# Gated convolution mixer, causal attention and two feed-forward blocks with norms

A Trainium2 kernel in raw Bass, and a series of changes to it. Each change is traced through the code, then its result is given.

The sync queue streams weight slots into the six places of `raw`. The scalar engine copies each slot into a float32r high part, and the vector engine subtracts that part to form the low part. The tensor engine accumulates high-by-high, high-by-low and low-by-high products into the PSUM banks `pair` and `acc`, while the scalar and vector engines evacuate them, apply gates, taps and gains and split the results again. GpSimd builds the identity and the mask, computes the inverse roots and takes a few elementwise steps, half of one slot's low part among them. Semaphore counts order the work: the `landed` family for loads, `w_hi_ready` and `w_lo_ready` for splits, and `slot_done` for finished slots.

## The inputs

The reference program's inputs, by name, type and shape:

~~~text
x: float32 [1, 256, 1024]
norm_mix: float32 [2, 1024]
norm_ffn: float32 [2, 1024]
ffn_w_up: float32 [2, 1024, 5632]
ffn_conv: float32 [2, 3, 2816]
ffn_conv_b: float32 [2, 2816]
ffn_w_down: float32 [2, 2816, 1024]
a_w_in: float32 [1, 1024, 3072]
a_conv: float32 [1, 3, 1024]
a_w_out: float32 [1, 1024, 1024]
kv_norm: float32 [1024]
w_kv: float32 [1024, 2048]
b_w_q: float32 [1, 1024, 1024]
b_w_o: float32 [1, 1024, 1024]
final_norm: float32 [1024]
~~~

## The kernel

This version passes the check below. Parts that the changes do not touch are left out, as marked.

~~~python
from contextlib import ExitStack
import concourse.bass as bass
from concourse import mybir
F32 = mybir.dt.float32
F32R = mybir.dt.float32r
ALU = mybir.AluOpType
ACT = mybir.ActivationFunctionType
AX_X = mybir.AxisListType.X
P = 128
EPS = 1e-6
RAW = 6
SPLIT = 3
MASKED = -1e30
def slot_order(D, F):
    units = F // 256
    order = []
    for i in range(D // 256):
        order += [("a_w_in", 0, D + 256 * i, False), ("a_w_in", 0, 2 * D + 256 * i, False)]
    order += [("a_w_in", 0, 256 * i, False) for i in range(D // 256)]
    order += [("a_w_out", 0, 256 * i, True) for i in range(D // 256)]
    def ffn(l):
        pieces = []
# ... lines 23 to 33 left out
def build(nc, x, x_columns, weights, params, norm_ffn, final_norm, out, F, TAPS):
    _, S, D = x.shape
    KD = D // P
    NH = D // P
    UNITS = F // (2 * P)
    FT = F // P
    COLS = KD * 256
    SCALE = float(P) ** -0.5
    SLOPE = [2.0 ** (-8.0 * (h + 1) / NH) for h in range(NH)]
    assert S == 2 * P and D == 1024 and UNITS * 2 * P == F and COLS == 2 * D and UNITS % 4 == 3
    A_IN, A_B, A_OUT = 0, KD, KD + KD // 2
    FFN = [A_OUT + KD // 2, 0]
# ... lines 46 to 49 left out
    SLOTS = FFN[1] + 3 * UNITS
    assert tuple(weights.shape) == (SLOTS, P, COLS)
    LOOPED = 4
    TURN = 3 * LOOPED
    TURNS = (UNITS - 3) // LOOPED
    assert TURN % RAW == 0 and TURN % SPLIT == 0
    AHEAD = [FFN[0] + 1, V0 + 1, FFN[1] + 1]
    SPARE = SPLIT
# ... lines 58 to 80 left out
    def gate_slot(l, j):
        return FFN[l] + (2 * j if j < 2 else 3 * j - 2)
    def after(n, turn, step):
        return n if turn is None else n + step * turn
    x_rows = x[0].rearrange("(t p) n -> p t n", p=P)
    out_rows = out[0].rearrange("(t p) n -> p t n", p=P)
    with ExitStack() as ctx:
        def sb(name, shape, dt=F32):
            return ctx.enter_context(nc.sbuf_tensor(name, shape, dt))
        def sem(name):
            return ctx.enter_context(nc.semaphore(name))
# ... lines 92 to 138 left out
        pair = [ctx.enter_context(nc.psum_tensor(f"pair{i}", [P, 2, 512], F32)) for i in range(2)]
        acc = [[ctx.enter_context(nc.psum_tensor(f"acc{t}{h}", [P, 512], F32)) for h in range(2)] for t in range(2)]
# ... lines 141 to 235 left out
        tail_scaled = sem("tail_scaled")
        def split_slot(s):
            return wgt[:, 0, place(s), :], wgt[:, 1, place(s), :]
        STAT = [0, 1, 2, 2, 3, 4]
        GAIN = {1: norm_ffn[0], 4: norm_ffn[1], 5: final_norm}
        HID = [hA, hA, hA, hB, hA]
        LAST = [A_OUT + KD // 2 - 1, FFN[0] + 3 * UNITS - 1, O0 + KD // 2 - 1, FFN[1] + 3 * UNITS - 1]
        GAINED = [1, 4, 5]
        def hidden(n, t, h):
            return step4(n - 1, t, h)
        def turned(n, t, h):
            return hidden(n if n < 3 else n - 1, t, h)
        def by_feature(t, h):
            return normed[:, t, 512 * h:512 * h + 512].rearrange("p (k n) -> p k n", k=4)
        def step4(n, t, h):
            return 4 * n + 2 * t + h + 1
        def a_turn(i, b):
            return 2 * i + b + 1
        def f_turn(l, j, b):
            return 2 * (l * (UNITS - 1) + j - 1) + b + 1
        def head_bank(h):
            return pair[0][:, h % 2, :] if h >= NH - 2 else acc[h // 2 % 2][h % 2][:]
        TAIL = 640
        late = [pair[g][:, 0, 0:256] for g in range(2)]
        def split_kq(part, i):
            return part[:, i // 2 % 2, i % 2, :].rearrange("p (e n) -> p e n", e=2)
        block = ctx.enter_context(nc.Block())
        @block.sync
        def _(sp):
            def load(s):
                if s >= RAW:
                    sp.wait_ge(w_lo_ready, s - RAW + 1)
                if s == AHEAD[2] + RAW:
                    sp.wait_ge(ahead_rest, 1)
                sp.dma_start(raw[:, s % RAW, :], weights[s]).then_inc(landed[s % RAW], 16)
            def load_half(s, g, landing):
                part = slice(g * COLS // 2, (g + 1) * COLS // 2)
                sp.dma_start(raw[:, s, part], weights[s, :, part]).then_inc(landing, 16)
            def x_part(q):
                part = slice(KD + D // 2 * q if q else 0, KD + D // 2 * (q + 1))
                sp.dma_start(begin[:, part], x_columns[:, part]).then_inc(x_T_in[q], 16)
            def quarter(s, q):
                part = slice(q * COLS // 4, (q + 1) * COLS // 4)
                landing = landed[s] if q == 3 else (first_landed, second_landed)[s][q]
                sp.dma_start(raw[:, s, part], weights[s, :, part]).then_inc(landing, 16)
            def x_tile(t):
                sp.dma_start(xs[:, t, :], x_rows[:, t, :]).then_inc(x_in[t], 16)
            for q in range(2):
                x_part(q)
                quarter(0, q)
                quarter(1, q)
            for q in (2, 3):
                x_part(q)
                quarter(0, q)
            for q in (2, 3):
                quarter(1, q)
            load_half(2, 0, third_landed)
            x_tile(0)
            load_half(2, 1, landed[2])
            x_tile(1)
            sp.dma_start(par[:], params).then_inc(par_in, 16)
            load_half(3, 0, fourth_landed)
            load_half(3, 1, landed[3])
            for s in range(4, SLOTS):
                load(s)
            for h in range(2):
                sp.wait_ge(normed_ready, hidden(5, 0, h))
                sp.dma_start(out_rows[:, 0, 512 * h:512 * h + 512],
                             normed[:, 0, 512 * h:512 * h + 512]).then_inc(stored, 16)
            sp.wait_ge(tail_scaled, 1)
            sp.dma_start(out_rows[:, 1, 0:TAIL], normed[:, 1, 0:TAIL]).then_inc(stored, 16)
            sp.wait_ge(stored, 64)
        @block.gpsimd
        def _(pool):
            def root(z, t):
                pool.wait_ge(ms_full, 2 * z + t + 1)
                pool.tensor_tensor(rstd[:, t:t + 1], msq[:, t, 1:2], minus_half[:], ALU.pow).then_inc(rstd_ready, 1)
            pool.memset(ident[:], 0.0).then_inc(zeroed, 1)
            pool.memset(minus_half[:], -0.5).then_inc(zeroed, 1)
            pool.wait_ge(zeroed, 2)
            pool.affine_select(out=ident[:], in_=ident[:], compare_op=ALU.not_equal, fill=1.0, base=0,
                               pattern=[[-1, P]], channel_multiplier=1).then_inc(consts, 1)
            pool.wait_ge(inv_all_ready, 1)
            for i in range(KD // 2):
                pool.wait_ge(a_sum, a_turn(i, 0))
                c = a_whole[:, 0]
                pool.tensor_tensor(c, c, inv_all.unsqueeze(1).to_broadcast([P, 2, S]), ALU.mult).then_inc(c_scaled, 1)
            for t in range(2):
                root(0, t)
            pool.wait_ge(c_scaled, KD // 2)
            pool.iota(dist[:, 0:128], pattern=[[1, 128]], base=0, channel_multiplier=-1,
                      allow_small_or_imprecise_dtypes=True).then_inc(zeroed, 1)
            pool.iota(dist[:, 128:384], pattern=[[1, 256]], base=-P, channel_multiplier=-1,
                      allow_small_or_imprecise_dtypes=True).then_inc(zeroed, 1)
            pool.wait_ge(zeroed, 4)
            pool.affine_select(out=dist[:, 0:128], in_=dist[:, 0:128], compare_op=ALU.is_ge, fill=MASKED, base=0,
                               pattern=[[-1, 128]], channel_multiplier=1).then_inc(consts, 1)
            pool.affine_select(out=dist[:, 128:384], in_=dist[:, 128:384], compare_op=ALU.is_ge, fill=MASKED, base=P,
                               pattern=[[-1, 256]], channel_multiplier=1).then_inc(consts, 1)
            for z in range(1, 5):
                if z == 3:
                    pool.wait_ge(ahead_hi, 3)
                    whi, wlo = [w[:, COLS // 2:] for w in split_slot(AHEAD[2])]
                    pool.tensor_tensor(wlo, raw[:, AHEAD[2] % RAW, COLS // 2:], whi.bitcast(F32),
                                       ALU.subtract).then_inc(ahead_rest, 1)
                root(z, 0)
                root(z, 1)
        @block.scalar
        def _(act):
            def hi(s, turn=None):
                act.wait_ge(landed[s % RAW], after(16 * (s // RAW + 1), turn, 16 * (TURN // RAW)))
                if s >= SPLIT:
                    act.wait_ge(slot_done, after(before(s) + 1, turn, TURN))
                act.activation(split_slot(s)[0], raw[:, s % RAW, :], ACT.Copy).then_inc(w_hi_ready, 2 if s + 1 in AHEAD else 1)
            def hi_ahead(o):
                s = AHEAD[o]
                act.wait_ge(landed[s % RAW], 16 * (s // RAW + 1))
                if o == 2:
                    act.wait_ge(slot_done, O0)
                act.activation(split_slot(s)[0], raw[:, s % RAW, :], ACT.Copy).then_inc(ahead_hi, 1)
            def square(z, t, h):
                part = xs[:, t, 512 * h:512 * h + 512]
                if z:
                    act.wait_ge(x_new, step4(z - 1, t, h))
                    spare = acc[t][h][:]
                else:
                    act.wait_ge(x_in[t], 16)
                    spare = acc[t][h][:]
                act.activation(spare, part, ACT.Square, accum_out=sumsq[:, t, h:h + 1]).then_inc(squared, 1)
            def start_hi(k):
                act.wait_ge(x_T_in[k // 2], 16)
                act.activation(hA[:, 0, k, :], x_T0[:, k, :], ACT.Copy, scale=g_par[:, k:k + 1]).then_inc(start_hi_ready, 1)
            def h_hi(n, t, h):
                if n == 2:
                    act.wait_ge(kv_scaled, 2 * t + h + 1)
                elif n == 3:
                    act.wait_ge(normed_ready, hidden(3, t, h))
                else:
                    act.wait_ge(x_T, turned(n, t, h))
                part = by_feature(t, h) if n in (2, 3) else tr[h].rearrange("p (k n) -> p k n", k=4)
                act.activation(HID[n][:, 0, 4 * h:4 * h + 4, P * t:P * t + P], part, ACT.Copy).then_inc(h_hi_ready, 1)
            def load_gain(n):
                if n > 1:
# ... lines 379 to 396 left out
            def shared_boundary():
# ... lines 398 to 405 left out
                act.wait_ge(x_new, step4(1, 1, 1))
                act.activation(normed[:, 1, 512:], xs[:, 1, 512:], ACT.Copy, scale=rstd[:, 1:2]).then_inc(late_normed, 1)
                for h in range(2):
                    h_hi(2, 1, h)
            def copy_opening(s, t, o, r):
                if t:
                    act.wait_ge(slot_done, s + 2)
                else:
                    act.wait_ge(rows_done, r)
                act.activation(opening[:, t, :], by_rows[t], ACT.Copy).then_inc(opening_copied, 1)
            def tap_zero(l, j, gate, turn=None):
                g = glu[:, j % 2]
# ... lines 418 to 423 left out
            def silu(U, j, turn=None):
                g = glu[:, j % 2]
                act.wait_ge(conv_op, after(4 * U + 4, turn, 4 * LOOPED))
                act.activation(g, g, ACT.Silu).then_inc(silu_done, 1)
            def acts(U, j, turn=None):
                act.wait_ge(act_full, after(U + 1, turn, LOOPED))
                act.activation(act_hi[:, j % 4], glu[:, j % 2], ACT.Copy).then_inc(act_hi_ready, 1)
            def unit(l, j, turn=None):
                s, U = gate_slot(l, j), l * UNITS + j
                if j >= 3:
                    hi(s + 2, turn)
                act.wait_ge(slot_done, after(s + 1, turn, TURN))
                if U:
                    act.wait_ge(conv_op, after(4 * U, turn, 4 * LOOPED))
                act.activation(whole[:, 0], cross[0], ACT.Copy).then_inc(f_cross, 1)
                hi(s + 3, turn)
                act.wait_ge(f_sum, after(f_turn(l, j, 0), turn, 2 * LOOPED))
                tap_zero(l, j, whole[:, 0], turn)
                silu(U, j, turn)
                act.wait_ge(slot_done, after(s + 2, turn, TURN))
                act.wait_ge(act_full, after(U, turn, LOOPED))
                act.activation(whole[:, 1], cross[1], ACT.Copy).then_inc(f_cross, 1)
                hi(s + 4, turn)
                acts(U, j, turn)
# ... lines 448 to 471 left out
            def kq_copy(i):
                act.wait_ge(slot_done, KQ0 + i + 1)
                if i >= 2:
                    act.wait_ge(kq_lo_ready, i - 1)
                else:
                    act.wait_ge(h_lo_ready, hidden(3, 1, i))
                act.activation(whole[:, i % 2], cross[i % 2], ACT.Copy).then_inc(kq_cross, 1)
            def kq(i):
                act.wait_ge(kq_sum, i + 1)
                act.activation(kq_first[:, i // 2 % 2, i % 2], whole[:, i % 2, :, 0:P], ACT.Copy).then_inc(kq_full_ready, 1)
                tok = slice(P if i % 2 else 0, S)
                act.activation(split_kq(kq_hi, i)[:, :, tok], whole[:, i % 2, :, tok], ACT.Copy).then_inc(kq_hi_ready, 1)
            def v(q, t):
                if t:
                    act.wait_ge(slot_done, V0 + 2 * q + 2)
                else:
                    act.wait_ge(rows_done, 2 + q)
                dst = (v_hi, v_own)[t]
                act.activation(dst[:, 512 * q:512 * q + 512], by_rows[t], ACT.Copy).then_inc(v_hi_ready, 1)
            def first_pieces_hi():
                act.wait_ge(first_landed[0], 16)
                for k in range(2):
                    part = slice(256 * k, 256 * k + 256)
                    act.activation(split_slot(0)[0][:, part], raw[:, 0, part], ACT.Copy).then_inc(first_hi if k else first_piece, 1)
            def quarter_hi(s, q):
                act.wait_ge(landed[s] if q == 3 else (first_landed, second_landed)[s][q], 16)
                part = slice(q * COLS // 4, (q + 1) * COLS // 4)
                act.activation(split_slot(s)[0][:, part], raw[:, s, part],
                               ACT.Copy).then_inc(w_hi_ready if q == 3 else (first_hi, second_hi)[s], 1)
            def half_hi(s, g):
                act.wait_ge(landed[s] if g else (third_landed, fourth_landed)[s - 2], 16)
                part = slice(g * COLS // 2, (g + 1) * COLS // 2)
                act.activation(split_slot(s)[0][:, part], raw[:, s, part],
                               ACT.Copy).then_inc(w_hi_ready if g else (third_hi, fourth_hi)[s - 2], 1)
            act.wait_ge(warmed, 1)
            act.activation(mx[:, 0, :], warm_tile[:, 0:2], ACT.Copy).then_inc(table_loaded, 1)
            start_hi(0)
            start_hi(1)
            first_pieces_hi()
            quarter_hi(1, 0)
            start_hi(2)
            start_hi(3)
            for s in range(2):
                quarter_hi(s, 1)
            for q in (2, 3):
                start_hi(2 * q)
                start_hi(2 * q + 1)
                quarter_hi(0, q)
            for q in (2, 3):
                quarter_hi(1, q)
            def mixer_cross(i, b):
                if i < KD // 2:
                    act.wait_ge(slot_done, A_IN + 2 * i + b + 1)
                    if i:
                        act.wait_ge(*((a_conv_done, 2 * i) if b else (cx_ready, i)))
                else:
                    act.wait_ge(slot_done, A_B + 2 * (i - KD // 2) + b + 1)
                    k = 2 * (i - KD // 2) + b
                    act.wait_ge(*((gated, k - 1) if k >= 2 else (a_conv_done, KD) if k else (cx_ready, KD // 2)))
                act.activation(a_whole[:, b], cross[b], ACT.Copy).then_inc(a_cross, 1)
            mixer_cross(0, 0)
            half_hi(2, 0)
            square(0, 0, 0)
            square(0, 0, 1)
            half_hi(2, 1)
            mixer_cross(0, 1)
            square(0, 1, 0)
            square(0, 1, 1)
            half_hi(3, 0)
            half_hi(3, 1)
            act.wait_ge(inv_T, 1)
            act.activation(inv_all, acc[0][0][:, 0:S], ACT.Copy).then_inc(inv_all_ready, 1)
            hi(4)
            for i in range(1, KD // 2):
                mixer_cross(i, 0)
                hi(2 * i + 3)
                mixer_cross(i, 1)
                hi(2 * i + 4)
            def mixed(i):
                act.wait_ge(gated, i + 1)
                act.activation(mix_hi[:, 2 * i:2 * i + 2, :], conv_out[:, 2 * i:2 * i + 2, :],
                               ACT.Copy).then_inc(mix_hi_ready, 1)
            for k in range(KD // 2):
                mixer_cross(KD // 2 + k // 2, k % 2)
# ... lines 556 to 585 left out
            def heads_probs(p):
                for e in range(2):
                    act.wait_ge(probs_T, 2 * p + e + 1)
                    bank = head_bank(2 * p + e)
                    act.activation(pt_own[:, e, :], bank[:, 256:384], ACT.Copy).then_inc(pt_own_ready, 1)
                    act.activation(pt_hi[:, e, :], bank[:, 0:256], ACT.Copy).then_inc(pt_hi_ready, 1)
            def heads_mixed(p):
                for e in range(2):
                    act.wait_ge(heads_out, 2 * p + e + 1)
                    act.activation(mix_hi[:, 2 * p + e, :], head_bank(2 * p + e)[:, 0:256], ACT.Copy).then_inc(mix_hi_ready, 1)
            for p in range(NH // 2 - 1):
                kq_copy(2 * p + 2)
# ... lines 598 to 617 left out
            def last_boundary():
                def scale_first(h):
                    cols = slice(512 * h, 512 * h + 512)
                    act.wait_ge(gained, step4(GAINED.index(5), 0, h))
                    act.activation(normed[:, 0, cols], normed[:, 0, cols], ACT.Copy, scale=rstd[:, 0:1]).then_inc(normed_ready, 1)
                for h in range(2):
                    square(4, 0, h)
# ... lines 625 to 627 left out
                def square_late(g):
                    act.activation(acc[1][1][:, 256 * g:256 * g + 256], late[g], ACT.Square, scale=float(D) ** -0.5,
                                   accum_out=tail_sq[:, g:g + 1]).then_inc(tail_squared, 1)
                act.wait_ge(tail_done, 1)
                square_late(0)
                scale_first(1)
                act.wait_ge(slot_done, LAST[3] + 1)
                square_late(1)
                act.wait_ge(rstd_ready, 10)
                act.wait_ge(gained, step4(GAINED.index(5), 1, 2))
                act.activation(normed[:, 1, TAIL:], normed[:, 1, TAIL:], ACT.Copy, scale=rstd[:, 1:2]).then_inc(tail_normed, 1)
                act.wait_ge(tail_normed, 1)
                act.dma_start(out_rows[:, 1, TAIL:], normed[:, 1, TAIL:]).then_inc(stored, 16)
            last_boundary()
        @block.vector
        def _(dve):
            def lo(s, turn=None):
                dve.wait_ge(w_hi_ready, after(s + 1, turn, TURN))
                whi, wlo = split_slot(s)
                dve.tensor_tensor(wlo, raw[:, s % RAW, :], whi.bitcast(F32),
                                  ALU.subtract).then_inc(w_lo_ready, 2 if s + 1 in AHEAD else 1)
# ... lines 649 to 654 left out
            def lo_ahead(o):
                dve.wait_ge(ahead_hi, o + 1)
                cols = slice(0, COLS // 2 if o == 2 else COLS)
                whi, wlo = [w[:, cols] for w in split_slot(AHEAD[o])]
                dve.tensor_tensor(wlo, raw[:, AHEAD[o] % RAW, cols], whi.bitcast(F32), ALU.subtract).then_inc(ahead_lo, 1)
# ... lines 660 to 675 left out
            def apply_gain(n, t, h):
                dve.wait_ge(gain_in, 16 * (GAINED.index(n) + 1))
                dve.wait_ge(x_new, step4(STAT[n] - 1, t, h))
                cols = slice(512 * h, 512 * h + 512)
                dve.tensor_tensor(normed[:, t, cols], xs[:, t, cols], gain[:, cols], ALU.mult).then_inc(gained, 1)
# ... lines 681 to 752 left out
            def glued(l, j, up, turn=None):
                U, g = l * UNITS + j, glu[:, j % 2]
                dve.wait_ge(silu_done, after(U + 1, turn, LOOPED))
                dve.tensor_tensor(g, g, up, ALU.mult).then_inc(act_full, 1)
            def acts(l, j, turn=None):
                U, g = l * UNITS + j, glu[:, j % 2]
                dve.wait_ge(act_hi_ready, after(U + 1, turn, LOOPED))
                dve.tensor_tensor(act_lo[:, j % 4], g, act_hi[:, j % 4].bitcast(F32),
                                  ALU.subtract).then_inc(act_lo_ready, 1)
            def unit(l, j, turn=None):
# ... lines 763 to 768 left out
                taps(l, j, whole[:, 0], turn)
                dve.wait_ge(f_cross, after(f_turn(l, j, 1), turn, 2 * LOOPED))
                dve.tensor_tensor(whole[:, 1], whole[:, 1], main[1], ALU.add).then_inc(f_sum, 1)
                dve.wait_ge(f_sum, after(f_turn(l, j, 1), turn, 2 * LOOPED))
                glued(l, j, whole[:, 1], turn)
                lo(s + 4, turn)
                acts(l, j, turn)
            def ffn(l):
# ... lines 777 to 789 left out
                if l == 0:
                    lo_ahead(1)
                    lo(V0)
            def a_whole_sum(i, b):
                dve.wait_ge(a_cross, a_turn(i, b))
                dve.tensor_tensor(a_whole[:, b], a_whole[:, b], main[b], ALU.add).then_inc(a_sum, 1)
            c_all, cx = a_whole[:, 0], a_whole[:, 1]
            def c_times_x(i):
                dve.wait_ge(a_sum, a_turn(i, 1))
                dve.wait_ge(c_scaled, i + 1)
                dve.tensor_tensor(cx, c_all, cx, ALU.mult).then_inc(cx_ready, 1)
            def conv_taps(i, halves=(0, 1)):
                dve.wait_ge(cx_ready, i + 1)
                for e in halves:
                    f = 2 * i + e
                    tap = [a_par[:, c * KD + f:c * KD + f + 1] for c in range(TAPS)]
                    dve.tensor_scalar(conv_out[:, f, :], cx[:, e, :], tap[2], None, ALU.mult).then_inc(a_conv_op, 1)
                    dve.wait_ge(a_conv_op, 2 * f + 1)
                    dve.scalar_tensor_tensor(out=conv_out[:, f, 1:S], in0=cx[:, e, 0:S - 1], scalar=tap[1],
                                             in1=conv_out[:, f, 1:S], op0=ALU.mult, op1=ALU.add).then_inc(a_conv_op, 1)
                    dve.wait_ge(a_conv_op, 2 * f + 2)
                    dve.scalar_tensor_tensor(out=conv_out[:, f, 2:S], in0=cx[:, e, 0:S - 2], scalar=tap[0],
                                             in1=conv_out[:, f, 2:S], op0=ALU.mult, op1=ALU.add).then_inc(a_conv_done, 1)
# ... lines 813 to 819 left out
            def mixed(k):
                dve.wait_ge(mix_hi_ready, k + 1)
                dve.tensor_tensor(mix_lo[:, 2 * k:2 * k + 2, :], conv_out[:, 2 * k:2 * k + 2, :],
                                  mix_hi[:, 2 * k:2 * k + 2, :].bitcast(F32), ALU.subtract).then_inc(mix_lo_ready, 1)
            def kq_whole(i):
                dve.wait_ge(kq_cross, i + 1)
                dve.tensor_tensor(whole[:, i % 2], whole[:, i % 2], main[i % 2], ALU.add).then_inc(kq_sum, 1)
            def kq(i):
                dve.wait_ge(kq_hi_ready, i + 1)
                tok = slice(P if i % 2 else 0, S)
                hi, low = [split_kq(k, i)[:, :, tok] for k in (kq_hi, kq_lo)]
                dve.tensor_tensor(low, whole[:, i % 2, :, tok], hi.bitcast(F32), ALU.subtract).then_inc(kq_lo_ready, 1)
            def v(q):
                dve.wait_ge(v_hi_ready, 2 * q + 1)
                cols = slice(512 * q, 512 * q + 512)
                dve.tensor_tensor(v_lo[:, cols], by_rows[0], v_hi[:, cols].bitcast(F32),
                                  ALU.subtract).then_inc(v_lo_ready, 1)
# ... lines 837 to 850 left out
                dve.wait_ge(rinv_ready, h + 1)
                for t, cols in ((0, slice(0, 128)), (1, slice(128, 384))):
                    dve.tensor_scalar(logits[:, e, cols], logits[:, e, cols], rinv[:, e, t:t + 1], None,
                                      ALU.mult).then_inc(probs_ready, 1)
            def start_lo(k):
                dve.wait_ge(start_hi_ready, k + 1)
                dve.scalar_tensor_tensor(out=hA[:, 1, k, :], in0=x_T0[:, k, :], scalar=g_par[:, k:k + 1],
                                         in1=hA[:, 0, k, :].bitcast(F32), op0=ALU.mult,
                                         op1=ALU.subtract).then_inc(start_lo_ready, 1)
            def quarter_lo(s, q):
                dve.wait_ge(*((w_hi_ready, s + 1) if q == 3 else ((first_hi, second_hi)[s], q + 1)))
                part = slice(q * COLS // 4, (q + 1) * COLS // 4)
                whi, wlo = [w[:, part] for w in split_slot(s)]
                dve.tensor_tensor(wlo, raw[:, s, part], whi.bitcast(F32),
                                  ALU.subtract).then_inc(w_lo_ready if q == 3 else (first_lo, second_lo)[s], 1)
            def half_lo(s, g):
                dve.wait_ge(*((w_hi_ready, s + 1) if g else ((third_hi, fourth_hi)[s - 2], 1)))
                part = slice(g * COLS // 2, (g + 1) * COLS // 2)
                whi, wlo = [w[:, part] for w in split_slot(s)]
                dve.tensor_tensor(wlo, raw[:, s, part], whi.bitcast(F32),
                                  ALU.subtract).then_inc(w_lo_ready if g else (third_lo, fourth_lo)[s - 2], 1)
            dve.memset(warm_tile[:], 1.0).then_inc(warmed, 1)
            for q in range(2):
                start_lo(2 * q)
                start_lo(2 * q + 1)
                quarter_lo(0, q)
                quarter_lo(1, q)
            for q in (2, 3):
                start_lo(2 * q)
                start_lo(2 * q + 1)
                quarter_lo(0, q)
            for q in (2, 3):
# ... lines 883 to 889 left out
            dve.wait_ge(ms_full, 2)
            dve.reciprocal(inv_ms[:], msq[:, :, 1]).then_inc(inv_ready, 1)
            half_lo(3, 0)
            half_lo(3, 1)
            c_times_x(0)
            dve.wait_ge(par_in, 16)
            conv_taps(0, (0,))
            for i in range(1, KD // 2):
                a_whole_sum(i, 0)
                conv_taps(i - 1, (1,))
                lo(2 * i + 2)
                lo(2 * i + 3)
                a_whole_sum(i, 1)
                c_times_x(i)
                conv_taps(i, (0,))
            conv_taps(KD // 2 - 1, (1,))
            lo(KD + 2)
            for k in range(KD // 2):
                gate_a(k)
                if k < KD // 2 - 1:
                    lo(A_B + k + 3)
                mixed(k)
# ... lines 912 to 937 left out
            def heads_probs(p):
                for e in range(2):
                    dve.wait_ge(pt_hi_ready, 2 * p + e + 1)
                    dve.tensor_tensor(pt_lo[:, e, :], head_bank(2 * p + e)[:, 0:256], pt_hi[:, e, :].bitcast(F32),
                                      ALU.subtract).then_inc(pt_lo_ready, 1)
            def heads_mixed(p):
                for e in range(2):
                    dve.wait_ge(mix_hi_ready, KD // 2 + 2 * p + e + 1)
                    dve.tensor_tensor(mix_lo[:, 2 * p + e, :], head_bank(2 * p + e)[:, 0:256],
                                      mix_hi[:, 2 * p + e, :].bitcast(F32), ALU.subtract).then_inc(mix_lo_ready, 1)
# ... lines 948 to 975 left out
            def last_boundary():
                def gain_late(g):
                    cols = slice(512 + 256 * g, 768 + 256 * g)
                    dve.tensor_tensor(normed[:, 1, cols], late[g], gain[:, cols], ALU.mult).then_inc(gained, 1)
                dve.wait_ge(slot_done, LAST[3] - 1)
                for g in range(2):
                    dve.tensor_tensor(late[g], xs[:, 1, 512 + 256 * g:768 + 256 * g], acc[1][1][:, 256 * g:256 * g + 256],
# ... lines 983 to 1006 left out
        def _(pe):
            def split_matmul(dst, parts, first, last):
                (sh, sl), (mh, ml) = parts
                pe.matmul(dst, sh, mh, start=first, stop=False)
                pe.matmul(dst, sh, ml, start=False, stop=False)
                return pe.matmul(dst, sl, mh, start=False, stop=last)
            def onto(dst, parts):
                (sh, sl), (mh, ml) = parts
                pe.matmul(dst, sh, mh, start=False, stop=False, skip_group_check=True)
                pe.matmul(dst, sh, ml, start=False, stop=False, skip_group_check=True)
                return pe.matmul(dst, sl, mh, start=False, stop=False, skip_group_check=True)
            def wait_slot(s, turn=None):
                if s in AHEAD:
                    pe.wait_ge(ahead_lo, AHEAD.index(s) + 1)
                    if s == AHEAD[2]:
                        pe.wait_ge(ahead_rest, 1)
                    return
                pe.wait_ge(w_lo_ready, after(s + 1, turn, TURN))
            def project(s, b, hid, halves, turn=None):
                whi, wlo = split_slot(s)
                def both(e, first):
                    for k in range(KD):
                        w = slice(256 * k + P * e, 256 * k + P * e + P)
                        last = pe.matmul(pair[b][:, e, :].rearrange("p (a n) -> p a n", a=2), whi[:, w], hid[:, :, k, :],
                                         start=first and k == 0, stop=not first and k == KD - 1, skip_group_check=not first)
                    return last
                def narrow(e, first):
                    for k in range(KD):
                        w = slice(256 * k + P * e, 256 * k + P * e + P)
                        last = pe.matmul(pair[b][:, e, 0:S], wlo[:, w], hid[:, 0, k, :],
                                         start=first and k == 0, stop=k == KD - 1)
                    return last
                for turn_of, run in enumerate((narrow, both) if b else (both, narrow)):
                    if run is narrow:
                        wait_slot(s, turn)
                    for e in halves:
                        last = run(e, turn_of == 0)
                return last
            def part_both(s, b, ks):
                whi = split_slot(s)[0]
                for e in range(2):
                    for k in ks:
# ... lines 1049 to 1058 left out
            def rows_of_two(s, t, n=None, late=None):
# ... lines 1060 to 1076 left out
                return last
            def accumulate(s, left, t, e, first=False, closes=None):
                ah, al = [part[:, P * t:P * t + P] for part in left[e]]
                wh, wl = [[w[:, D * e + 512 * h:D * e + 512 * h + 512] for h in range(2)] for w in split_slot(s)]
# ... lines 1081 to 1103 left out
            def finish_last(sA, leftA, ready_A, leftB, ready_B):
# ... lines 1105 to 1116 left out
                for g in range(2):
                    for s, left in ((sA, leftA), (sB, leftB)):
                        whi, wlo = split_slot(s)
                        for e in range(2):
                            act_parts = [part[:, P:2 * P] for part in left[e]]
                            w = slice(D * e + 512 + 256 * g, D * e + 768 + 256 * g)
                            last = onto(late[g], (act_parts, (whi[:, w], wlo[:, w])))
                    last.then_inc(*((slot_done, 2) if g else (tail_done, 1)))
            def finish(sA, leftA, ready_A, leftB, ready_B, n):
                sB = sA + 1
# ... lines 1127 to 1134 left out
                for e in range(2):
                    last = accumulate(sA, leftA, 1, e)
                last.then_inc(slot_done, 1)
                accumulate_half(sB, leftB, 1, 0).then_inc(acc_done, 1)
                transposes(n, 0)
                accumulate_half(sB, leftB, 1, 1).then_inc(slot_done, 1)
            def open_two(s, n):
                wait_slot(s)
                wait_slot(s + 1)
                rows_of_two(s, 0, n, lambda: transposes(n, 1)).then_inc(rows_done, 1)
                rows_of_two(s, 1, n).then_inc(slot_done, 2)
            def turn_opening(o, t):
                pe.wait_ge(opening_copied, 2 * o + t + 1)
# ... lines 1148 to 1152 left out
                        last.then_inc(opening_T, 1)
            def two_after_opening(s, o):
                wait_slot(s)
                turn_opening(o, 0)
                project(s, 0, hA, (0,))
                turn_opening(o, 1)
                project(s, 0, hA, (1,)).then_inc(slot_done, 1)
                wide_slot(s + 1, 1, hA)
            def wide_slot(s, b, hid, turn=None):
                if b:
                    wait_slot(s, turn)
                else:
                    pe.wait_ge(w_hi_ready, after(s + 1, turn, TURN))
                project(s, b, hid, (0, 1), None if b else turn).then_inc(slot_done, 1)
            def deep_slot(s, left, first=False, turn=None, closes=None):
                wait_slot(s, turn)
                for t in range(2):
                    for e in range(2):
                        last = accumulate(s, left, t, e, first=(first and e == 0), closes=closes if t and e else None)
                last.then_inc(slot_done, 1)
            def mix_pair(i):
                return [(mix_hi[:, 2 * i + e, :], mix_lo[:, 2 * i + e, :]) for e in range(2)]
            def act_pair(j):
                return [(act_hi[:, j % 4, e, :], act_lo[:, j % 4, e, :]) for e in range(2)]
            def gate_up(l, j, turn=None):
                s = gate_slot(l, j)
                for b in range(2):
                    pe.wait_ge(f_sum, after(f_turn(l, j - 1, b), turn, 2 * LOOPED))
                    wide_slot(s + b, b, hA, turn)
            def down(l, j, turn=None):
                U = l * UNITS + j - 2
                pe.wait_ge(act_lo_ready, after(U + 1, turn, LOOPED))
                deep_slot(gate_slot(l, j) + 2, act_pair(j - 2), first=(j == 2), turn=turn, closes=1 if l and j == UNITS - 1 else None)
            def ffn(l, n):
# ... lines 1187 to 1195 left out
                U = l * UNITS + j
# ... lines 1197 to 1202 left out
            def fill(count):
                for _ in range(count):
                    pe.matmul(pair[1][:, 1, 0:P], warm_tile[:], warm_tile[:], start=True, stop=True)
            fill(11)
            def quarter(s, q):
                for k in (2 * q, 2 * q + 1):
                    if s == q == k == 0:
                        pe.wait_ge(first_piece, 1)
                    else:
                        pe.wait_ge(*((w_hi_ready, s + 1) if q == 3 else ((first_hi, second_hi)[s], q + 1)))
                    pe.wait_ge(start_lo_ready, k + 1)
                    part_both(s, s, (k,))
                pe.wait_ge(*((w_lo_ready, s + 1) if q == 3 else ((first_lo, second_lo)[s], q + 1)))
                return part_narrow(s, s, (2 * q, 2 * q + 1))
            def half_both(s, g):
                pe.wait_ge(*((w_hi_ready, s + 1) if g else ((third_hi, fourth_hi)[s - 2], 1)))
                part_both(s, s - 2, range(4 * g, 4 * g + 4))
            def half_narrow(s, g):
                pe.wait_ge(*((w_lo_ready, s + 1) if g else ((third_lo, fourth_lo)[s - 2], 1)))
                return part_narrow(s, s - 2, range(4 * g, 4 * g + 4))
            for q in range(2):
                quarter(0, q)
                quarter(1, q)
            quarter(0, 2)
            quarter(0, 3).then_inc(slot_done, 1)
            quarter(1, 2)
            quarter(1, 3).then_inc(slot_done, 1)
            pe.wait_ge(a_sum, a_turn(0, 0))
            half_both(2, 0)
            half_both(2, 1)
            half_narrow(2, 0)
            pe.wait_ge(consts, 1)
            pe.wait_ge(inv_ready, 1)
            for t in range(2):
                last = pe.transpose(acc[0][0][:, P * t:P * t + P], inv_ms[:, t:t + 1].to_broadcast([P, P]), ident[:])
            last.then_inc(inv_T, 1)
            half_narrow(2, 1).then_inc(slot_done, 1)
            pe.wait_ge(a_sum, a_turn(0, 1))
            half_both(3, 0)
            half_both(3, 1)
            half_narrow(3, 0)
            half_narrow(3, 1).then_inc(slot_done, 1)
            for i in range(2, KD // 2):
                for b in range(2):
                    pe.wait_ge(a_sum, a_turn(i - 1, b))
                    wide_slot(A_IN + 2 * i + b, b, hA)
            for k in range(KD // 2):
                pe.wait_ge(a_sum, a_turn(KD // 2 - 1 + k // 2, k % 2))
                wide_slot(A_B + k, k % 2, hA)
            for i in range(KD // 2 - 2):
                pe.wait_ge(mix_lo_ready, i + 1)
                deep_slot(A_OUT + i, mix_pair(i), first=(i == 0))
            i = KD // 2 - 2
            finish(A_OUT + i, mix_pair(i), (mix_lo_ready, i + 1), mix_pair(i + 1), (mix_lo_ready, i + 2), 1)
            ffn(0, 1)
# ... lines 1258 to 1262 left out
            pe.wait_ge(v_hi_ready, 2)
            rows_of_two(V0 + 2, 1).then_inc(slot_done, 2)
            wait_slot(KQ0)
            pe.wait_ge(v_lo_ready, 2)
            project(KQ0, 0, hA, (0, 1)).then_inc(slot_done, 1)
            pe.wait_ge(v_hi_ready, 4)
            pe.wait_ge(h_lo_ready, hidden(3, 1, 1))
            wide_slot(KQ0 + 1, 1, hB)
            def scores(h):
# ... lines 1272 to 1276 left out
                K = (kq_hi[:, par, 0, 256 * e:256 * e + 256], kq_lo[:, par, 0, 256 * e:256 * e + 256])
                Q = (kq_hi[:, par, 1, 256 * e:256 * e + 256], kq_lo[:, par, 1, 256 * e:256 * e + 256])
# ... lines 1279 to 1286 left out
            def weigh(h):
# ... lines 1288 to 1291 left out
                pe.matmul(dst[:, P:256], v_own[:, head], pt_own[:, e, :],
                          start=False, stop=True).then_inc(heads_out, 1)
            pe.wait_ge(squared, step4(2, 1, 1))
            for p in range(NH // 2 - 1):
                sK, sQ = KQ0 + 2 * p + 2, KQ0 + 2 * p + 3
                wait_slot(sK)
                pe.wait_ge(kq_sum, 2 * p + 1)
                project(sK, 0, hA, (0, 1)).then_inc(slot_done, 1)
                if p:
                    weigh(2 * p - 2)
# ... lines 1302 to 1308 left out
            def out_rows_of(i, t):
                for e in range(2):
                    last = accumulate(O0 + i, mix_pair(i), t, e, first=(i == 0 and e == 0))
                return last
# ... lines 1313 to 1322 left out
            pe.wait_ge(mix_lo_ready, KD // 2 + 6)
            out_rows_of(0, 0).then_inc(slot_done, 1)
            transpose_probs(2 * p)
            transpose_probs(2 * p + 1)
            out_rows_of(1, 0).then_inc(slot_done, 1)
            weigh(2 * p)
            weigh(2 * p + 1)
            finish(O0 + 2, mix_pair(2), (mix_lo_ready, KD // 2 + 6), mix_pair(3), (mix_lo_ready, KD // 2 + 8), 4)
            ffn(1, 4)
def kernel(**inputs):
# ... lines 1333 to 1336 left out
    D, F, TAPS = named["x"].shape[2], named["ffn_conv"].shape[2], named["a_conv"].shape[1]
    def columns(a):
        return a.reshape(-1, P).T
    def slot(name, layer, at, by_rows):
        w = named[name] if layer is None else named[name][layer]
        if by_rows:
            return w[at:at + 256].reshape(2, P, D).transpose(1, 0, 2).reshape(P, -1)
        return w[:, at:at + 256].reshape(D // P, P, 256).transpose(1, 0, 2).reshape(P, -1)
# ... lines 1345 to 1357 left out
    for name in arrays:
        a = arrays[name] = np.ascontiguousarray(arrays[name])
        args.append(nc.dram_tensor(name, a.shape, mybir.dt.from_np(a.dtype), kind="ExternalInput").ap())
    args.append(nc.dram_tensor("out", arrays["in_x"].shape, F32, kind="ExternalOutput").ap())
# ... lines 1362 to 1364 left out
~~~

## The check

Each version is built for the chip and then run in the instruction-level simulator with its race detector on. The run must end, and the outputs must be finite and agree with the reference within bounds. A version can fail by a data race (a PSUM bank conflict among them), a semaphore race, a deadlock, NaN or inf, wrong values, a read of memory that it has not written, or a refusal by the build. The simulator fills memory that was never written with NaN and refuses most reads of bytes that still belong to an earlier tile.

## Change 1, to the kernel above

This one passes the check and is taken as given; a later change starts from it.

~~~diff
--- before.py
+++ after.py
@@ -259,6 +259,9 @@
         late = [pair[g][:, 0, 0:256] for g in range(2)]
         def split_kq(part, i):
             return part[:, i // 2 % 2, i % 2, :].rearrange("p (e n) -> p e n", e=2)
+        def x_part(engine, q):
+            part = slice(KD + D // 2 * q if q else 0, KD + D // 2 * (q + 1))
+            engine.dma_start(begin[:, part], x_columns[:, part]).then_inc(x_T_in[q], 16)
         block = ctx.enter_context(nc.Block())
         @block.sync
         def _(sp):
~~~

## Change 2, on top of change 1

~~~diff
--- before.py
+++ after.py
@@ -274,9 +274,6 @@
             def load_half(s, g, landing):
                 part = slice(g * COLS // 2, (g + 1) * COLS // 2)
                 sp.dma_start(raw[:, s, part], weights[s, :, part]).then_inc(landing, 16)
-            def x_part(q):
-                part = slice(KD + D // 2 * q if q else 0, KD + D // 2 * (q + 1))
-                sp.dma_start(begin[:, part], x_columns[:, part]).then_inc(x_T_in[q], 16)
             def quarter(s, q):
                 part = slice(q * COLS // 4, (q + 1) * COLS // 4)
                 landing = landed[s] if q == 3 else (first_landed, second_landed)[s][q]
@@ -284,11 +281,10 @@
             def x_tile(t):
                 sp.dma_start(xs[:, t, :], x_rows[:, t, :]).then_inc(x_in[t], 16)
             for q in range(2):
-                x_part(q)
                 quarter(0, q)
                 quarter(1, q)
             for q in (2, 3):
-                x_part(q)
+                x_part(sp, q)
                 quarter(0, q)
             for q in (2, 3):
                 quarter(1, q)
@@ -491,11 +487,10 @@
                     act.wait_ge(rows_done, 2 + q)
                 dst = (v_hi, v_own)[t]
                 act.activation(dst[:, 512 * q:512 * q + 512], by_rows[t], ACT.Copy).then_inc(v_hi_ready, 1)
-            def first_pieces_hi():
+            def second_piece_hi():
                 act.wait_ge(first_landed[0], 16)
-                for k in range(2):
-                    part = slice(256 * k, 256 * k + 256)
-                    act.activation(split_slot(0)[0][:, part], raw[:, 0, part], ACT.Copy).then_inc(first_hi if k else first_piece, 1)
+                part = slice(256, 512)
+                act.activation(split_slot(0)[0][:, part], raw[:, 0, part], ACT.Copy).then_inc(first_hi, 1)
             def quarter_hi(s, q):
                 act.wait_ge(landed[s] if q == 3 else (first_landed, second_landed)[s][q], 16)
                 part = slice(q * COLS // 4, (q + 1) * COLS // 4)
@@ -506,11 +501,13 @@
                 part = slice(g * COLS // 2, (g + 1) * COLS // 2)
                 act.activation(split_slot(s)[0][:, part], raw[:, s, part],
                                ACT.Copy).then_inc(w_hi_ready if g else (third_hi, fourth_hi)[s - 2], 1)
+            for q in range(2):
+                x_part(act, q)
             act.wait_ge(warmed, 1)
             act.activation(mx[:, 0, :], warm_tile[:, 0:2], ACT.Copy).then_inc(table_loaded, 1)
             start_hi(0)
             start_hi(1)
-            first_pieces_hi()
+            second_piece_hi()
             quarter_hi(1, 0)
             start_hi(2)
             start_hi(3)
@@ -541,9 +538,9 @@
             square(0, 1, 0)
             square(0, 1, 1)
             half_hi(3, 0)
-            half_hi(3, 1)
             act.wait_ge(inv_T, 1)
             act.activation(inv_all, acc[0][0][:, 0:S], ACT.Copy).then_inc(inv_all_ready, 1)
+            half_hi(3, 1)
             hi(4)
             for i in range(1, KD // 2):
                 mixer_cross(i, 0)
@@ -860,6 +857,9 @@
                 dve.scalar_tensor_tensor(out=hA[:, 1, k, :], in0=x_T0[:, k, :], scalar=g_par[:, k:k + 1],
                                          in1=hA[:, 0, k, :].bitcast(F32), op0=ALU.mult,
                                          op1=ALU.subtract).then_inc(start_lo_ready, 1)
+            def first_piece_hi():
+                dve.wait_ge(first_landed[0], 16)
+                dve.tensor_copy(split_slot(0)[0][:, 0:256], raw[:, 0, 0:256]).then_inc(first_piece, 1)
             def quarter_lo(s, q):
                 dve.wait_ge(*((w_hi_ready, s + 1) if q == 3 else ((first_hi, second_hi)[s], q + 1)))
                 part = slice(q * COLS // 4, (q + 1) * COLS // 4)
@@ -873,6 +873,7 @@
                 dve.tensor_tensor(wlo, raw[:, s, part], whi.bitcast(F32),
                                   ALU.subtract).then_inc(w_lo_ready if g else (third_lo, fourth_lo)[s - 2], 1)
             dve.memset(warm_tile[:], 1.0).then_inc(warmed, 1)
+            first_piece_hi()
             for q in range(2):
                 start_lo(2 * q)
                 start_lo(2 * q + 1)
@@ -899,10 +900,10 @@
             conv_taps(0, (0,))
             for i in range(1, KD // 2):
                 a_whole_sum(i, 0)
+                lo(2 * i + 2)
                 conv_taps(i - 1, (1,))
-                lo(2 * i + 2)
+                a_whole_sum(i, 1)
                 lo(2 * i + 3)
-                a_whole_sum(i, 1)
                 c_times_x(i)
                 conv_taps(i, (0,))
             conv_taps(KD // 2 - 1, (1,))
@@ -1025,7 +1026,7 @@
                         pe.wait_ge(ahead_rest, 1)
                     return
                 pe.wait_ge(w_lo_ready, after(s + 1, turn, TURN))
-            def project(s, b, hid, halves, turn=None):
+            def project(s, b, hid, halves, turn=None, narrow_first=None):
                 whi, wlo = split_slot(s)
                 def both(e, first):
                     for k in range(KD):
@@ -1039,7 +1040,7 @@
                         last = pe.matmul(pair[b][:, e, 0:S], wlo[:, w], hid[:, 0, k, :],
                                          start=first and k == 0, stop=k == KD - 1)
                     return last
-                for turn_of, run in enumerate((narrow, both) if b else (both, narrow)):
+                for turn_of, run in enumerate((narrow, both) if (b if narrow_first is None else narrow_first) else (both, narrow)):
                     if run is narrow:
                         wait_slot(s, turn)
                     for e in halves:
@@ -1233,12 +1234,12 @@
             pe.wait_ge(a_sum, a_turn(0, 0))
             half_both(2, 0)
             half_both(2, 1)
-            half_narrow(2, 0)
             pe.wait_ge(consts, 1)
             pe.wait_ge(inv_ready, 1)
             for t in range(2):
                 last = pe.transpose(acc[0][0][:, P * t:P * t + P], inv_ms[:, t:t + 1].to_broadcast([P, P]), ident[:])
             last.then_inc(inv_T, 1)
+            half_narrow(2, 0)
             half_narrow(2, 1).then_inc(slot_done, 1)
             pe.wait_ge(a_sum, a_turn(0, 1))
             half_both(3, 0)
@@ -1247,8 +1248,10 @@
             half_narrow(3, 1).then_inc(slot_done, 1)
             for i in range(2, KD // 2):
                 for b in range(2):
+                    s = A_IN + 2 * i + b
                     pe.wait_ge(a_sum, a_turn(i - 1, b))
-                    wide_slot(A_IN + 2 * i + b, b, hA)
+                    pe.wait_ge(w_hi_ready, s + 1)
+                    project(s, b, hA, (0, 1), narrow_first=False).then_inc(slot_done, 1)
             for k in range(KD // 2):
                 pe.wait_ge(a_sum, a_turn(KD // 2 - 1 + k // 2, k % 2))
                 wide_slot(A_B + k, k % 2, hA)
~~~

The change issues two `x_part` loads from the scalar queue, moves the first weight piece to the vector engine, and reorders splits, sums and narrow matmuls. Two things are to be checked: whether `quarter_lo(0, 0)` reads `split_slot(0)[0][:, 0:256]` only after `first_piece_hi` has completed its write, and whether `project` with `narrow_first=False` accumulates odd slots correctly in `pair[1]`.

`first_piece_hi` on the vector engine writes `split_slot(0)[0][:, 0:256]` and adds 1 to `first_piece`. `second_piece_hi` on the scalar engine writes columns 256 to 512 and adds 1 to `first_hi`. `quarter_lo(0, 0)` reads `whi` over columns 0 to 512, and its only wait is `first_hi` at 1. The scalar copy behind that count waited for `first_landed[0]` and, earlier, `warmed`, so the count covers the vector `memset` but not the vector copy.

The Trainium skill, "VectorE: DVE Perf Modes", states that program order does not make a same-engine read after write safe. It also reports that one intervening vector instruction removes the stale read. `start_lo(0)` and `start_lo(1)` stand between, but that report is a measurement of particular cases and no semaphore orders this pair.

With `narrow_first=False`, `both` opens the bank with `start=True` over 512 columns, and `narrow` adds into the first 256 of them after `wait_slot`. Slots 5 and 7 accumulate correctly. The read of the first 256 columns remains an unordered read after write.

Verdict: it fails with a data race.

Result: the version failed with a data race.

~~~text
RaceCondition: Single-core race (core 0)
READ(wgt) without proper synchronization with prior op WRITE(wgt) which is DVE instruction #2, but this READ is only synchronized with DVE instructions through #1.
Prior Instruction I-1348 : DVE TensorCopy wait:S[first_landed0]>=16 out=[dt.float32r@wgt_set:[[16384, 128], [1, 256]]] in=[dt.float32@raw_set:[[12288, 128], [1, 256]]]  update:S[first_piece]++1
Current Instruction I-1354 : DVE TensorTensor wait:S[first_hi]>=1 out=[dt.float32r@wgt_set+8192:[[16384, 128], [1, 512]]] in=[dt.float32@raw_set:[[12288, 128], [1, 512]], dt.float32@wgt_set:[[16384, 128], [1, 512]]] op=AluOpType.subtract  update:S[first_lo]++1
~~~

## Change 3, to the kernel above

This one passes the check and is taken as given; a later change starts from it.

~~~diff
--- before.py
+++ after.py
@@ -1159,11 +1159,8 @@
                 project(s, 0, hA, (1,)).then_inc(slot_done, 1)
                 wide_slot(s + 1, 1, hA)
             def wide_slot(s, b, hid, turn=None):
-                if b:
-                    wait_slot(s, turn)
-                else:
-                    pe.wait_ge(w_hi_ready, after(s + 1, turn, TURN))
-                project(s, b, hid, (0, 1), None if b else turn).then_inc(slot_done, 1)
+                pe.wait_ge(w_hi_ready, after(s + 1, turn, TURN))
+                project(s, b, hid, (0, 1), turn).then_inc(slot_done, 1)
             def deep_slot(s, left, first=False, turn=None, closes=None):
                 wait_slot(s, turn)
                 for t in range(2):
@@ -1230,7 +1227,6 @@
             pe.wait_ge(a_sum, a_turn(0, 0))
             half_both(2, 0)
             half_both(2, 1)
-            half_narrow(2, 0)
             pe.wait_ge(consts, 1)
             pe.wait_ge(inv_ready, 1)
             for t in range(2):
~~~

## Change 4, on top of change 3

~~~diff
--- before.py
+++ after.py
@@ -259,6 +259,9 @@
         late = [pair[g][:, 0, 0:256] for g in range(2)]
         def split_kq(part, i):
             return part[:, i // 2 % 2, i % 2, :].rearrange("p (e n) -> p e n", e=2)
+        def x_part(engine, q):
+            part = slice(KD + D // 2 * q if q else 0, KD + D // 2 * (q + 1))
+            engine.dma_start(begin[:, part], x_columns[:, part]).then_inc(x_T_in[q], 16)
         block = ctx.enter_context(nc.Block())
         @block.sync
         def _(sp):
@@ -488,11 +491,10 @@
                     act.wait_ge(rows_done, 2 + q)
                 dst = (v_hi, v_own)[t]
                 act.activation(dst[:, 512 * q:512 * q + 512], by_rows[t], ACT.Copy).then_inc(v_hi_ready, 1)
-            def first_pieces_hi():
+            def second_piece_hi():
                 act.wait_ge(first_landed[0], 16)
-                for k in range(2):
-                    part = slice(256 * k, 256 * k + 256)
-                    act.activation(split_slot(0)[0][:, part], raw[:, 0, part], ACT.Copy).then_inc(first_hi if k else first_piece, 1)
+                part = slice(256, 512)
+                act.activation(split_slot(0)[0][:, part], raw[:, 0, part], ACT.Copy).then_inc(first_hi, 1)
             def quarter_hi(s, q):
                 act.wait_ge(landed[s] if q == 3 else (first_landed, second_landed)[s][q], 16)
                 part = slice(q * COLS // 4, (q + 1) * COLS // 4)
@@ -503,11 +505,15 @@
                 part = slice(g * COLS // 2, (g + 1) * COLS // 2)
                 act.activation(split_slot(s)[0][:, part], raw[:, s, part],
                                ACT.Copy).then_inc(w_hi_ready if g else (third_hi, fourth_hi)[s - 2], 1)
+            for q in range(2):
+                x_part(act, q)
             act.wait_ge(warmed, 1)
             act.activation(mx[:, 0, :], warm_tile[:, 0:2], ACT.Copy).then_inc(table_loaded, 1)
+            for q in (2, 3):
+                x_part(act, q)
             start_hi(0)
             start_hi(1)
-            first_pieces_hi()
+            second_piece_hi()
             quarter_hi(1, 0)
             start_hi(2)
             start_hi(3)
@@ -538,9 +544,9 @@
             square(0, 1, 0)
             square(0, 1, 1)
             half_hi(3, 0)
-            half_hi(3, 1)
             act.wait_ge(inv_T, 1)
             act.activation(inv_all, acc[0][0][:, 0:S], ACT.Copy).then_inc(inv_all_ready, 1)
+            half_hi(3, 1)
             hi(4)
             for i in range(1, KD // 2):
                 mixer_cross(i, 0)
@@ -857,8 +863,13 @@
                 dve.scalar_tensor_tensor(out=hA[:, 1, k, :], in0=x_T0[:, k, :], scalar=g_par[:, k:k + 1],
                                          in1=hA[:, 0, k, :].bitcast(F32), op0=ALU.mult,
                                          op1=ALU.subtract).then_inc(start_lo_ready, 1)
+            def first_piece_hi():
+                dve.wait_ge(first_landed[0], 16)
+                dve.tensor_copy(split_slot(0)[0][:, 0:256], raw[:, 0, 0:256]).then_inc(first_piece, 1)
             def quarter_lo(s, q):
                 dve.wait_ge(*((w_hi_ready, s + 1) if q == 3 else ((first_hi, second_hi)[s], q + 1)))
+                if s == q == 0:
+                    dve.wait_ge(first_piece, 1)
                 part = slice(q * COLS // 4, (q + 1) * COLS // 4)
                 whi, wlo = [w[:, part] for w in split_slot(s)]
                 dve.tensor_tensor(wlo, raw[:, s, part], whi.bitcast(F32),
@@ -870,6 +881,7 @@
                 dve.tensor_tensor(wlo, raw[:, s, part], whi.bitcast(F32),
                                   ALU.subtract).then_inc(w_lo_ready if g else (third_lo, fourth_lo)[s - 2], 1)
             dve.memset(warm_tile[:], 1.0).then_inc(warmed, 1)
+            first_piece_hi()
             for q in range(2):
                 start_lo(2 * q)
                 start_lo(2 * q + 1)
@@ -896,10 +908,13 @@
             conv_taps(0, (0,))
             for i in range(1, KD // 2):
                 a_whole_sum(i, 0)
+                lo(2 * i + 2)
                 conv_taps(i - 1, (1,))
-                lo(2 * i + 2)
+                if i == 1:
+                    a_whole_sum(i, 1)
                 lo(2 * i + 3)
-                a_whole_sum(i, 1)
+                if i > 1:
+                    a_whole_sum(i, 1)
                 c_times_x(i)
                 conv_taps(i, (0,))
             conv_taps(KD // 2 - 1, (1,))
@@ -1036,7 +1051,7 @@
                         last = pe.matmul(pair[b][:, e, 0:S], wlo[:, w], hid[:, 0, k, :],
                                          start=first and k == 0, stop=k == KD - 1)
                     return last
-                for turn_of, run in enumerate((narrow, both) if b else (both, narrow)):
+                for turn_of, run in enumerate((both, narrow)):
                     if run is narrow:
                         wait_slot(s, turn)
                     for e in halves:
@@ -1232,6 +1247,7 @@
             for t in range(2):
                 last = pe.transpose(acc[0][0][:, P * t:P * t + P], inv_ms[:, t:t + 1].to_broadcast([P, P]), ident[:])
             last.then_inc(inv_T, 1)
+            half_narrow(2, 0)
             half_narrow(2, 1).then_inc(slot_done, 1)
             pe.wait_ge(a_sum, a_turn(0, 1))
             half_both(3, 0)
@@ -1240,8 +1256,9 @@
             half_narrow(3, 1).then_inc(slot_done, 1)
             for i in range(2, KD // 2):
                 for b in range(2):
+                    s = A_IN + 2 * i + b
                     pe.wait_ge(a_sum, a_turn(i - 1, b))
-                    wide_slot(A_IN + 2 * i + b, b, hA)
+                    wide_slot(s, b, hA)
             for k in range(KD // 2):
                 pe.wait_ge(a_sum, a_turn(KD // 2 - 1 + k // 2, k % 2))
                 wide_slot(A_B + k, k % 2, hA)
~~~

The change issues `x_part` loads from the scalar queue, moves the first weight piece to the vector engine, makes `project` always run `both` first, and restores `half_narrow(2, 0)`. Two things are to be checked: whether all writes to `begin` have landed once `x_T_in[q]` reaches 16, and whether `w_hi_ready` in `wide_slot` guarantees that `whi` of an `AHEAD` slot is written before `both` reads it.

The scalar queue now calls `x_part(act, q)` for q = 0 to 3. The sync block keeps its own `x_part(q)` and calls it for the same four values. Both send `x_columns[:, part]` to `begin[:, part]`; for q = 0 that is columns 0 to 520, twice. Neither call waits for anything: one is the sync queue's first load, the other opens the scalar queue. Two queues therefore write the same bytes with no semaphore between them.

The count breaks as well. `x_T_in[0]` receives 32, while `start_hi` waits for 16, and the Trainium skill, "DMA: Bandwidth & Descriptors", states that one DMA's increments can fill the count for another on the same semaphore. The two writes are met first, since each is the first load of its queue and waits for nothing.

`hi` adds 2 to `w_hi_ready` where `s + 1 in AHEAD`, so the count reaches 18 after slot 16, while slot 17 = `AHEAD[0]` is written by `hi_ahead`, which adds to `ahead_hi` instead. The count still covers slot 17, since `hi_ahead(0)` comes before `hi(16)` on the scalar engine and the increment of the later activation covers the earlier one. The mixer loops pass only slots 4 to 11, none of them such a slot. The double write of `begin` already breaks the version.

Verdict: it fails with a data race.

Result: the version failed with a data race.

~~~text
RaceCondition: Single-core race (core 0)
WRITE(begin) without proper synchronization with prior op WRITE(begin) that updates x_T_in0 to 16, but this WRITE only waited on x_T_in0 >= 0. Both are SDMA packets (numbered per (queue, engine) ring, over the whole run, in the order their producers registered them): prior is packets on HWDGE queue of SP (qSPDynamicHW) engines 0,1,2,3,4,5,6,7,8,9,10,11,12,13,14,15 (#0 on engine 0); current is packets on HWDGE queue of Activation (qActDynamicHW) engines 0,1,2,3,4,5,6,7,8,9,10,11,12,13,14,15 (#0 on engine 0): different DMA queues, and nothing but a waited semaphore orders packets across queues.  [cut]
[cut]
~~~

## Change 5, to the kernel above

~~~diff
--- before.py
+++ after.py
@@ -271,9 +271,6 @@
             def load_half(s, g, landing):
                 part = slice(g * COLS // 2, (g + 1) * COLS // 2)
                 sp.dma_start(raw[:, s, part], weights[s, :, part]).then_inc(landing, 16)
-            def x_part(q):
-                part = slice(KD + D // 2 * q if q else 0, KD + D // 2 * (q + 1))
-                sp.dma_start(begin[:, part], x_columns[:, part]).then_inc(x_T_in[q], 16)
             def quarter(s, q):
                 part = slice(q * COLS // 4, (q + 1) * COLS // 4)
                 landing = landed[s] if q == 3 else (first_landed, second_landed)[s][q]
@@ -281,14 +278,11 @@
             def x_tile(t):
                 sp.dma_start(xs[:, t, :], x_rows[:, t, :]).then_inc(x_in[t], 16)
             for q in range(2):
-                x_part(q)
                 quarter(0, q)
                 quarter(1, q)
-            for q in (2, 3):
-                x_part(q)
-                quarter(0, q)
-            for q in (2, 3):
-                quarter(1, q)
+            for s in range(2):
+                for q in (2, 3):
+                    quarter(s, q)
             load_half(2, 0, third_landed)
             x_tile(0)
             load_half(2, 1, landed[2])
@@ -362,6 +356,9 @@
                     act.wait_ge(x_in[t], 16)
                     spare = acc[t][h][:]
                 act.activation(spare, part, ACT.Square, accum_out=sumsq[:, t, h:h + 1]).then_inc(squared, 1)
+            def x_part(q):
+                part = slice(KD + D // 2 * q if q else 0, KD + D // 2 * (q + 1))
+                act.dma_start(begin[:, part], x_columns[:, part]).then_inc(x_T_in[q], 16)
             def start_hi(k):
                 act.wait_ge(x_T_in[k // 2], 16)
                 act.activation(hA[:, 0, k, :], x_T0[:, k, :], ACT.Copy, scale=g_par[:, k:k + 1]).then_inc(start_hi_ready, 1)
@@ -503,8 +500,12 @@
                 part = slice(g * COLS // 2, (g + 1) * COLS // 2)
                 act.activation(split_slot(s)[0][:, part], raw[:, s, part],
                                ACT.Copy).then_inc(w_hi_ready if g else (third_hi, fourth_hi)[s - 2], 1)
+            for q in range(2):
+                x_part(q)
             act.wait_ge(warmed, 1)
             act.activation(mx[:, 0, :], warm_tile[:, 0:2], ACT.Copy).then_inc(table_loaded, 1)
+            for q in (2, 3):
+                x_part(q)
             start_hi(0)
             start_hi(1)
             first_pieces_hi()
~~~

The change moves all four `x_part` loads from the sync queue to the scalar queue, two before the `warmed` wait and two after the `table_loaded` activation, and rewrites the loop over the later weight quarters. Two things are to be checked: whether every read of `begin` follows the full landing counted by `x_T_in[q]`, and whether the scalar queue reaches each `x_part` before any wait that depends on it.

The scalar block's `x_part(q)` is now the only load into `begin` in the printed code. Its four slices are columns 0 to 520, 520 to 1032, 1032 to 1544 and 1544 to 2056, which do not overlap. Each is one DMA that adds 16 to its own `x_T_in[q]`. The Trainium skill, "DMA: Bandwidth & Descriptors", states that the full 16 means all data has landed. `start_hi(k)` waits for `x_T_in[k // 2]` at 16, so k = 2q and 2q + 1 follow part q, and `start_hi(0)`, first in order, covers part 0 with its eight leading columns. `start_lo(k)` waits for `start_hi_ready` at k + 1, which follows those waits.

On the scalar queue `x_part(0)` and `x_part(1)` precede every wait. Next comes `warmed`, raised by the vector engine's first instruction, which waits for nothing. The table activation, `x_part(2)` and `x_part(3)` follow, and only then `start_hi(0)`, so each load is issued ahead of the waits on it. The sync loops still load all eight quarters of slots 0 and 1 once, in the same order.

Verdict: it passes the check.

Result: the version passed the check.
